# A change to a kernel

A Trainium2 kernel in Tile. Each change is traced through the code before it is run; then its result is given, and at the end why.

## The inputs

From the reference program:

~~~python
D_MODEL = 2048
BATCH = 1
SEQ = 1024
DEPTH = 1
DEC_BATCH = 1
DEC_SEQ = 64
PAST_LEN = 256
CHUNK = 64
N_META = 16
D_CONV_BR = 1024
CONV_A_W = 3
N_HEADS = 8
HEAD_DIM = 128
D_DELTA = N_HEADS * HEAD_DIM
D_QKV = 3 * D_DELTA
CONV_QKV_W = 4
D_MIX = D_CONV_BR + D_DELTA
PROJ_SIZES = (D_CONV_BR, D_CONV_BR, D_CONV_BR, D_CONV_BR, D_QKV, D_DELTA, N_HEADS, N_HEADS)
D_PROJ = sum(PROJ_SIZES)
PROJ_CUTS = [int(c) for c in np.cumsum(PROJ_SIZES)[:-1]]
EPS = 1e-6
kernel_name = "hymba_conv_gdn_stream_step"
_drawn_inputs = setup_inputs
def setup_inputs(seed: int = 0) -> dict:
    key = jax.random.key(seed)
    ks = jax.random.split(key, 16)
    f32 = jnp.float32
    nrm = jax.random.normal
    x_prompt = nrm(ks[0], (BATCH, SEQ, D_MODEL), f32)
    x_sample = nrm(ks[1], (DEC_BATCH, DEC_SEQ, D_MODEL), f32)
    state_conv_a = nrm(ks[2], (DEPTH, DEC_BATCH, CONV_A_W - 1, D_CONV_BR), f32)
    state_conv_qkv = nrm(ks[3], (DEPTH, DEC_BATCH, CONV_QKV_W - 1, D_QKV), f32)
    state_delta = 0.1 * nrm(ks[4], (DEPTH, DEC_BATCH, N_HEADS, HEAD_DIM, HEAD_DIM), f32)
    meta_tokens = nrm(ks[5], (N_META, D_MODEL), f32)
    norm_w = 1.0 + 0.02 * nrm(ks[6], (DEPTH, D_MODEL), f32)
    w_in = nrm(ks[7], (DEPTH, D_MODEL, D_PROJ), f32) * (D_MODEL ** -0.5)
    conv_a_w = nrm(ks[8], (DEPTH, CONV_A_W, D_CONV_BR), f32) * (CONV_A_W ** -0.5)
    conv_qkv_w = nrm(ks[9], (DEPTH, CONV_QKV_W, D_QKV), f32) * (CONV_QKV_W ** -0.5)
    a_log = jnp.log(jax.random.uniform(ks[10], (DEPTH, N_HEADS), f32, 1.0, 16.0))
    dt0 = jnp.exp(jax.random.uniform(ks[11], (DEPTH, N_HEADS), f32, math.log(1e-3), math.log(1e-1)))
    dt_bias = dt0 + jnp.log(-jnp.expm1(-dt0))
    o_norm_w = 1.0 + 0.02 * nrm(ks[12], (DEPTH, HEAD_DIM), f32)
    w_out = nrm(ks[13], (DEPTH, D_MIX, D_MODEL), f32) * (D_MIX ** -0.5)
    final_norm_w = 1.0 + 0.02 * nrm(ks[14], (D_MODEL,), f32)
    return {"x_prompt": x_prompt, "x_sample": x_sample,
            "state_conv_a": state_conv_a, "state_conv_qkv": state_conv_qkv, "state_delta": state_delta,
            "meta_tokens": meta_tokens, "norm_w": norm_w, "w_in": w_in, "conv_a_w": conv_a_w,
            "conv_qkv_w": conv_qkv_w, "a_log": a_log, "dt_bias": dt_bias, "o_norm_w": o_norm_w,
            "w_out": w_out, "final_norm_w": final_norm_w}
def setup_inputs(seed=0):
    import zlib
    import numpy as np
    out = dict(_drawn_inputs(seed))
    spreads = {}
    factors = {}
    for name, (base, spread) in spreads.items():
        noise = np.random.default_rng([zlib.crc32(name.encode()), seed]).standard_normal(out[name].shape)
        drawn = base * np.exp(spread * noise) if base else spread * noise
        out[name] = __import__('jax').numpy.asarray(drawn.astype(out[name].dtype))
    for name, factor in factors.items():
        out[name] = (out[name] * factor).astype(out[name].dtype)
    return out
~~~

## The kernel

This version passes the check below. Parts that the changes do not touch are left out, as marked.

~~~python
from collections import deque
from contextlib import ExitStack
import concourse.bass as bass
import concourse.tile as tile
from concourse import mybir
from concourse._compat import with_exitstack
F32 = mybir.dt.float32
F32R = mybir.dt.float32r
BF16 = mybir.dt.bfloat16
I32 = mybir.dt.int32
AF = mybir.ActivationFunctionType
ALU = mybir.AluOpType
PSUM = bass.MemoryType.PSUM
DRAM = bass.MemoryType.DRAM
P = 128
D = 2048
NK = D // P
NM = 16
NS = 64
NP_ = 1024
NH = 8
NCH = 9
NG = 3 * NH
EPS = 1e-6
BIG = 1e4
PIECES = ((0, 336), (336, 384), (720, 384))
PW = 384
KQ, QQ, VQ, ZQ = 0, 1, 2, 3
AB, AC, AX, AZ = 0, 1, 2, 3
C_ID, C_MS, C_MT, C_M32, C_RS, C_RM = 0, 128, 256, 384, 512, 513
NC1 = 514
C_TRI, C_TRI0, C_ONE, C_ONES, C_ONEM = 0, 128, 256, 384, 512
NC2 = 640
K_CW, K_CA, K_SQ, K_SA, K_NW, K_OW, K_AL, K_DT = 0, 96, 120, 192, 208, 224, 225, 233
NKP = 241
class Timed:
    def __init__(self, eng, clk, key, fixed, per):
        self._e, self._c, self._k, self._f, self._p = eng, clk, key, fixed, per
    def __getattr__(self, name):
        fn = getattr(self._e, name)
        def call(out, *a, **k):
            n = 1
            for d in out.shape[1:]:
                n *= d
            c = self._c
            c[self._k] = max(c[self._k], c["pe"]) + self._f + n * self._p
            return fn(out, *a, **k)
        return call
@with_exitstack
def hymba_kernel(ctx: ExitStack, tc: tile.TileContext, hT, x_prompt, x_sample, w_in, w_ba, w_out, cst1, cst2, par,
                 s_delta, fnw, y_p, y_s, o_ca, o_cq, o_dp, o_ds):
    nc = tc.nc
    clk = {"pe": 0.0, "dve": 0.0, "act": 0.0}
    V = Timed(nc.vector, clk, "dve", 0.09, 0.00104)
    S = Timed(nc.scalar, clk, "act", 0.2, 0.00083)
    G, T, Q = nc.gpsimd, nc.tensor, nc.sync
    def mm(out, lhsT, rhs, start, stop):
        n = 1
        for d in rhs.shape[1:]:
            n *= d
        if lhsT.dtype == F32R:
            clk["pe"] += max(n / 2400 + 0.003, 0.107)
        else:
            clk["pe"] += 4 * max(n, lhsT.shape[1]) / 2400
        T.matmul(out, lhsT, rhs, start=start, stop=stop)
    def tr(out, in_, idn):
        clk["pe"] += 0.105
        T.transpose(out, in_, idn)
    dram = ctx.enter_context(tc.tile_pool(name="dram", bufs=1, space=DRAM))
    scr = [[[dram.tile([P, PW], F32, tag=f"s{h}{w}{p}", name=f"scr{h}{w}{p}") for p in range(3)] for w in range(4)]
           for h in range(NH)]
    yscr = [[dram.tile([P, PW], F32, tag=f"y{t}{p}", name=f"yscr{t}{p}") for p in range(3)] for t in range(16)]
    gscr = dram.tile([NH * NCH, P], F32, tag="gscr", name="gscr")
    e_in, e_out = ([dram.tile([1, 61952], F32, tag=f"{n}{i}", name=f"{n}{i}") for i in range(4)]
                   for n in ("e_in", "e_out"))
    knd, atd, qsd = ([dram.tile([P, 3, P], F32, tag=f"{n}{i}", name=f"{n}{i}") for i in range(NG)]
                     for n in ("knd", "atd", "qsd"))
    btd = [dram.tile([64, 3, 64], F32, tag=f"btd{i}", name=f"btd{i}") for i in range(NG)]
    kmd = [dram.tile([P, P], F32, tag=f"kmd{i}", name=f"kmd{i}") for i in range(NH)]
    def strided(t, dims):
        return bass.AP(t.tensor, t.offset, dims)
    def whole(t):
        return strided(t, [[416, P], [4448, 3], [1, P]])
    def blocks(t):
        return strided(t, [[4448, 12], [416, 32], [1, 32]])
    cpool = ctx.enter_context(tc.tile_pool(name="cpool", bufs=1))
    big = ctx.enter_context(tc.tile_pool(name="big", bufs=4))
    wpool = ctx.enter_context(tc.tile_pool(name="wpool", bufs=2))
    pj = ctx.enter_context(tc.tile_pool(name="pj", bufs=4, space=PSUM))
    mix = ctx.enter_context(ExitStack())
    cv = mix.enter_context(tc.tile_pool(name="cv", bufs=2))
    def const(shape, name, dt=F32):
        return cpool.tile(shape, dt, tag=name, name=name)
    pk = const([P, NKP], "pk")
    Q.dma_start(pk, par)
    cst = const([P, NC1], "cst")
    ident = cst[:, C_ID:C_ID + P]
    cah = const([P, 24], "cah")
    owh = const([P, 1], "owh")
    st_q = const([P, 24, 2, 3], "st_q")
    st_a = const([P, 8, 2, 2], "st_a")
    rs0 = const([P, PIECES[0][1]], "rs0")
    gc = const([P, NH, NCH], "gc")
    hb = const([P, NH, NCH], "hb")
    nb = const([P, NH, NCH], "nb")
    nbeg = const([P, NH, NCH], "nbeg")
    kds = const([P, NH, NCH], "kds")
    kdm = const([P, NH], "kdm")
    egl = const([P, NH, NCH], "egl")
    egs = const([P, NH], "egs")
    def rsqrt(y, t, v):
        V.tensor_scalar(t.bitcast(I32), v.bitcast(I32), 1, None, ALU.logical_shift_right)
        V.tensor_scalar(y.bitcast(I32), t.bitcast(I32), -1, 0x5F3759DF, ALU.mult, ALU.add)
        for _ in range(3):
            V.tensor_tensor(t, y, y, ALU.mult)
            V.scalar_tensor_tensor(t, t, -0.5, v, ALU.mult, ALU.mult)
            V.scalar_tensor_tensor(y, t, 1.5, y, ALU.add, ALU.mult)
    def rsqrt_of(pool, v, n, tag):
        y = pool.tile([P, n], F32, tag=tag + "y", name=tag + "y")
        t = pool.tile([P, n], F32, tag=tag + "t", name=tag + "t")
        rsqrt(y, t, v)
        return y
    big0 = big.tile([P, NK, 672], F32R, tag="big0", name="x0", bufs=1)
    xh, xl = [big0[:, :, 0:336]], [big0[:, :, 336:672]]
    raws = [big.tile([P, NK, PW], F32, tag="big", name=f"raw{p}") for p in (0, 1)]
    def x_tiles(p):
        for o, name in ((xh, "xh"), (xl, "xl")):
            o.append(big.tile([P, NK, PW], F32R, tag="big", name=f"{name}{p}"))
    x_tiles(1)
    convs = deque()
    gens = []
    done = set()
    state, scales, inv_done, pool_free = {}, {}, {}, [0.0]
    running = {}
    def step(it):
        try:
            d = next(it[1])
        except StopIteration:
            return False
        it[0] = max(clk.values()) + (d or 0.0)
        return True
    def pump():
        moved = True
        while moved:
            moved = False
            for k in list(running):
                if running[k][0] <= clk["pe"]:
                    moved = True
                    if not step(running[k]):
                        del running[k]
        while convs and clk["dve"] - clk["pe"] < 0.7:
            if not step(convs[0]):
                convs.popleft()
    def flush_convs():
        while convs:
            if not step(convs[0]):
                convs.popleft()
    class Weights:
        def __init__(self, specs, shape, *places):
            self.specs, self.shape, self.places = specs, shape, places
            self.bufs = [sum(p[2][i] for p in places) for i in range(2)]
            self.ahead = self.bufs[1]
            self.i = self.n_load = self.n_split = 0
            self.raw, self.out = deque(), deque()
        def room(self, i, kind, dt=F32R):
            pool, tag, bufs = self.places[i % len(self.places)]
            return pool.tile(self.shape, dt, tag=tag + kind, name="w" + kind, bufs=bufs[kind != "r"])
        def load(self):
            wr = self.room(self.n_load, "r", F32)
            Q.dma_start(wr, self.specs[self.n_load])
            self.raw.append(wr)
            self.n_load += 1
        def split(self):
            while self.n_load < min(self.n_split + self.bufs[0], len(self.specs)):
                self.load()
            wr = self.raw.popleft()
            wh = self.room(self.n_split, "h")
            S.copy(wh, wr)
            wl = self.room(self.n_split, "l")
            V.tensor_tensor(wl, wr, wh.bitcast(F32), ALU.subtract)
            self.out.append((wh, wl))
            self.n_split += 1
        def get(self):
            while self.n_split < min(self.i + self.ahead, len(self.specs)):
                self.split()
            self.i += 1
            return self.out.popleft()
    halo = {}
    def keep(w, src, i=0):
        t = cv.tile([P, 3], F32, tag=f"halo{w}{i}", name="halo", bufs=1)
        halo[w, i] = t[:, :src.shape[1]]
        V.tensor_copy(halo[w, i], src)
    def cvt(name, tag="raw"):
        return cv.tile([P, 387 if tag == "raw" else PW], F32, tag=tag, name=name,
                       bufs={"raw": 3, "acc": 2, "ac": 3}[tag])
    def taps(out, raw, n, w, width):
        V.tensor_scalar(out[:, :n], raw[:, 0:n], w[:, 0:1], None, ALU.mult)
        V.scalar_tensor_tensor(out[:, :n], raw[:, 1:1 + n], w[:, 1:2], out[:, :n], ALU.mult, ALU.add)
        yield
        for j in range(2, width):
            V.scalar_tensor_tensor(out[:, :n], raw[:, j:j + n], w[:, j:j + 1], out[:, :n], ALU.mult, ALU.add)
    def z_tile(h, p, ps):
        t = cvt("th")
        if p == 0:
            zr = cvt("zr")
            V.tensor_tensor(zr[:, :320], ps[:, 16:336], rs0[:, 16:336], ALU.mult)
            S.activation(t[:, :320], zr[:, :320], AF.Tanh, scale=0.5)
            yield
            o = cvt("zo", "acc")
            V.scalar_tensor_tensor(o[:, 0:64], t[:, 0:64], 1.0, zr[:, 0:64], ALU.add, ALU.mult)
            V.scalar_tensor_tensor(o[:, P:PW], t[:, 64:320], 1.0, zr[:, 64:320], ALU.add, ALU.mult)
            V.memset(o[:, 64:P], 0.0)
        else:
            o = cvt("zo", "acc")
            S.activation(t[:, :PW], ps[:, :PW], AF.Tanh, scale=0.5)
            V.scalar_tensor_tensor(o, t[:, :PW], 1.0, ps[:, :PW], ALU.add, ALU.mult)
            yield
        Q.dma_start(scr[h][ZQ][p], o)
        done.add((ZQ, h, p))
    def b_tile(h, w, p, ps):
        t24 = {QQ: 0, KQ: 8, VQ: 16}[w] + h
        raw = cvt("raw")
        if p == 0:
            n = 339
            m0 = 12 if w == QQ else 0
# ... lines 226 to 241 left out
        acc = cvt("acc", "acc")
# ... lines 243 to 318 left out
    def post(kind, i, w, p, ps):
        if kind == "a":
            g = a_tile(i, w, p, ps)
        elif w == ZQ:
            g = z_tile(i, p, ps)
        else:
            g = b_tile(i, w, p, ps)
        it = [0.0, g]
        if step(it):
            convs.append(it)
    TILE0 = {("a", AB): 0, ("a", AC): 8, ("a", AX): 16, ("a", AZ): 24,
             ("b", QQ): 32, ("b", KQ): 40, ("b", VQ): 48, ("b", ZQ): 56}
    SKIP = {("a", AB): 16, ("a", AC): 14, ("a", AX): 14, ("a", AZ): 16,
            ("b", QQ): 12, ("b", KQ): 0, ("b", VQ): 0, ("b", ZQ): 16}
    ALLP = (0, 1, 2)
    AORD = (AC, AX, AZ, AB)
    jobs = [("a", j, w, (p,)) for p in ALLP for j in (0, 1) for w in AORD]
    NFIRST = len(jobs) // 3
# ... lines 337 to 341 left out
    YORD = [k for k in range(NK) if k not in (7, 15)] + [15, 7]
    stream = [None]
    def project(js, first=lambda k: None):
        ps = {}
        for j in js:
            for p in j[3]:
                ps[j[:3] + (p,)] = pj.tile([P, 512], F32, tag="pj", name=f"pj{p}")
# ... lines 349 to 362 left out
    def project_all(n):
        for _ in range(n):
            for key, ps in project([jobs.pop(0)]).items():
                post(*key, ps)
    with ExitStack() as pro:
        xs = pro.enter_context(tc.tile_pool(name="xs", bufs=1))
        pp = pro.enter_context(tc.tile_pool(name="pp", bufs=1, space=PSUM))
        one = xs.tile([P, P], F32, tag="one", name="one")
        V.memset(one, 1.0)
        W = stream[0] = Weights(chunks[:12 * NFIRST], [P, 4, P], (wpool, "w", (2, 2)), (xs, "p", (2, 2)))
        def x_load(o, p, k, n):
            a, m = PIECES[p]
            Q.dma_start(o[:, :, :m], hT[:, k:k + n, a:a + m])
        def x_pair(p, i):
            n = PIECES[p][1]
            if p < 2:
                return raws[p][:, 2 * i:2 * i + 2, :n]
            t = xs.tile([P, 2, PW], F32, tag="xr", name="xr", bufs=3)
            x_load(t, p, 2 * i, 2)
            return t
        def x_square(t, acc, i, eng):
            n = t.shape[2]
            d = acc if i == 0 else xs.tile([P, 2, PW], F32, tag="sq", name="sq", bufs=2)
            if eng is S:
                S.activation(d[:, :, :n], t, AF.Square)
            else:
                eng.tensor_tensor(d[:, :, :n], t, t, ALU.mult)
            if i:
                G.tensor_tensor(acc[:, :, :n], acc[:, :, :n], d[:, :, :n], ALU.add)
        def x_rstd(p, acc, out):
            n = PIECES[p][1]
            ps = pp.tile([P, 512], F32, tag="pp", name="ssx")
# ... lines 395 to 399 left out
            v = xs.tile([P, 3], F32, tag="v", name="v")
# ... lines 401 to 405 left out
            dg = xs.tile([P, 3, P], F32, tag="dg", name="dg")
# ... lines 407 to 409 left out
            ps = pp.tile([P, 512], F32, tag="pp", name="rsx")
# ... lines 411 to 414 left out
        def x_split(p, i, t):
            for j in range(2):
                k, n = 2 * i + j, t.shape[2]
                w = pk[:, K_NW + k:K_NW + k + 1]
                S.activation(xh[p][:, k, :n], t[:, j], AF.Copy, scale=w)
                V.scalar_tensor_tensor(xl[p][:, k, :n], t[:, j], w, xh[p][:, k, :n].bitcast(F32), ALU.mult,
                                       ALU.subtract)
        def x_later(p):
            acc = xs.tile([P, 2, PW], F32, tag="acc", name="sqa")
            ahead = deque()
            for i in range(NK):
                while len(ahead) < (3 if p == 2 else 1) and i + len(ahead) < NK:
                    ahead.append(x_pair(p, (i + len(ahead)) % 8))
                t = ahead.popleft()
# ... lines 429 to 432 left out
                if i == 8:
                    yield X_LAG[1]
                    rsb = xs.tile([P, PW], F32, tag="rsb", name="rsb")
# ... lines 436 to 438 left out
                        x_tiles(2)
                G.tensor_tensor(t, t, rsb[:, None, :].to_broadcast([P, 2, PW]), ALU.mult)
                yield X_LAG[5]
                x_split(p, i - 8, t)
        X_LAG = (0.1, 2.6, 0.0, 3.4, 0.0, 1.8)
        for i in range(0, NK, 2):
            if i < 4 or i % 4 == 0:
                W.load()
            x_load(raws[0][:, i:i + 2, :], 0, i, 2)
        Q.dma_start(cst, cst1)
        V.tensor_scalar(cah, pk[:, K_CA:K_CA + 24], 0.5, None, ALU.mult)
        V.tensor_scalar(owh, pk[:, K_OW:K_OW + 1], 0.5, None, ALU.mult)
        acc = xs.tile([P, 2, PW], F32, tag="acc", name="sqa")
        split = set()
        def first(kc):
            if kc in split:
                return
            split.add(kc)
            for i in (kc // 2, kc // 2 + 1):
                if i < 3:
                    x_square(x_pair(0, i), acc, i, G)
                x_split(0, i, x_pair(0, i))
        W.ahead = 1
        held = project([jobs.pop(0), jobs.pop(0)], first)
        W.ahead = 4
        for j in range(3, 8):
            x_square(x_pair(0, j), acc, j, S)
        held.update(project([jobs.pop(0)]))
        for _ in x_rstd(0, acc, rs0):
            pass
        for k in range(0, NK, 4):
            x_load(raws[1][:, k:k + 4, :], 1, k, 4)
        running["x1"] = [0.0, x_later(1)]
        def posts(kc):
            if kc == 4:
                for key, ps in held.items():
                    post(*key, ps)
        for key, ps in project([jobs.pop(0)], posts).items():
            post(*key, ps)
        project_all(NFIRST - 4)
        for p in (1, 2):
            while running:
                clk["pe"] += 0.5
                pump()
            if p == 1:
                running["x2"] = [0.0, x_later(2)]
            project_all(NFIRST)
    stream[0] = Weights(chunks[12 * NFIRST:], [P, 4, P], (wpool, "w", (2, 2)))
    with ExitStack() as pro:
        xs = pro.enter_context(tc.tile_pool(name="gate", bufs=1))
        pp = pro.enter_context(tc.tile_pool(name="pg", bufs=2, space=PSUM))
        wb = xs.tile([P, NK, 16], F32, tag="wb", name="wb")
        Q.dma_start(wb, w_ba)
        project_all(1)
        wbs = xs.tile([P, NK, 32], F32R, tag="wbs", name="wbs")
        S.copy(wbs[:, :, 0:16], wb)
        V.tensor_tensor(wbs[:, :, 16:32], wb, wbs[:, :, 0:16].bitcast(F32), ALU.subtract)
        lg = xs.tile([32, NCH * P], F32, tag="lg", name="lg")
        V.memset(lg[:, 80:P], 0.0)
        for p in range(3):
            a, n = PIECES[p]
            ps = pj.tile([P, 512], F32, tag="pj", name="pjb")
            for k in range(NK):
                mm(ps[:32, :n], wbs[:, k, :], xh[p][:, k, :n], k == 0, False)
                mm(ps[:32, :n], wbs[:, k, :], xl[p][:, k, :n], False, k == NK - 1)
                pump()
            if p == 0:
                for d, s, m in ((0, 16, 64), (64, 0, 16), (P, 80, 256)):
                    V.tensor_tensor(lg[:, d:d + m], ps[:32, s:s + m], rs0[:32, s:s + m], ALU.mult)
            else:
                V.tensor_copy(lg[:, p * PW:(p + 1) * PW], ps[:32, :n])
        def gate():
            tl = xs.tile([P, NCH, 32], F32, tag="tl", name="tl")
            for c in range(NCH):
                tp = pp.tile([P, P], F32, tag="pp", name="tp")
                tr(tp[:, :32], lg[:, c * P:(c + 1) * P], ident[:32, :32])
                V.tensor_copy(tl[:, c, :], tp[:, :32])
                yield 0.0
            def t72(name):
                return xs.tile([P, NH, NCH], F32, tag=name, name=name)
            lb, la = t72("lb"), t72("la")
            for o, c0 in ((lb, 0), (la, 8)):
                V.tensor_tensor(o, tl[:, :, c0:c0 + 8].rearrange("p c h -> p h c"),
                                tl[:, :, 16 + c0:24 + c0].rearrange("p c h -> p h c"), ALU.add)
            th = t72("th")
            S.activation(th, lb, AF.Tanh, scale=0.5)
            V.tensor_scalar(hb, th, 0.25, 0.25, ALU.mult, ALU.add)
            V.tensor_scalar(nb, th, -0.5, -0.5, ALU.mult, ALU.add)
            V.tensor_tensor(la, la, pk[:, K_DT:K_DT + 8, None].to_broadcast([P, NH, NCH]), ALU.add)
            ab = t72("ab")
            S.activation(ab, la, AF.Abs)
            S.activation(ab, ab, AF.Exp, scale=-1.0)
            yield 0.3
            den, s1, s2, po = t72("den"), t72("s1"), t72("s2"), t72("po")
            V.tensor_scalar(den, ab, 2.0, None, ALU.add)
            V.reciprocal(den, den)
            V.tensor_tensor(s1, ab, den, ALU.mult)
            V.tensor_tensor(s2, s1, s1, ALU.mult)
            V.tensor_scalar(po, s2, 2.0 / 19, None, ALU.mult)
            yield 0.3
            for m in range(17, 1, -2):
                V.scalar_tensor_tensor(po, po, 2.0 / m, s2, ALU.add, ALU.mult)
            yield 0.5
            V.scalar_tensor_tensor(po, po, 2.0, s1, ALU.add, ALU.mult)
            V.scalar_tensor_tensor(po, la, 0.0, po, ALU.max, ALU.add)
            ea = xs.tile([P, 8], F32, tag="ea", name="ea")
            S.activation(ea, pk[:, K_AL:K_AL + 8], AF.Exp)
            V.tensor_scalar(ea, ea, -1.0, None, ALU.mult)
            g = t72("g")
            V.tensor_tensor(g, po, ea[:, :, None].to_broadcast([P, NH, NCH]), ALU.mult)
            c2 = xs.tile([P, NC2], F32, tag="c2", name="c2")
            Q.dma_start(c2, cst2)
            yield 2.8
            def summed(col, c0, c1):
                o = pp.tile([P, NH, NCH], F32, tag="pp", name="sm")
                mm(o[:, :, c0:c1], c2[:, col:col + P], g[:, :, c0:c1], True, True)
                return o[:, :, c0:c1]
            V.tensor_copy(gc[:, :, 0:1], summed(C_TRI0, 0, 1))
            V.tensor_copy(gc[:, :, 1:], summed(C_TRI, 1, NCH))
            gl, glm = t72("gl"), xs.tile([P, NH, 1], F32, tag="glm", name="glm")
            V.tensor_copy(gl[:, :, 0:1], summed(C_ONES, 0, 1))
            V.tensor_copy(glm, summed(C_ONEM, 0, 1))
            V.tensor_copy(gl[:, :, 1:], summed(C_ONE, 1, NCH))
            yield 0.3
            tp = pp.tile([P, P], F32, tag="pp", name="tp")
            tr(tp[:72, :], gc.rearrange("p h c -> p (h c)"), ident)
            gr = xs.tile([72, P], F32, tag="gr", name="gr")
            V.tensor_copy(gr, tp[:72, :])
            Q.dma_start(gscr, gr)
            yield 0.3
            S.activation(egl, gl, AF.Exp)
            V.tensor_copy(egs, egl[:, :, 0])
            eg = t72("eg")
            S.activation(eg, gc, AF.Exp)
            V.tensor_tensor(nbeg, eg, nb, ALU.mult)
            V.tensor_tensor(gl, gl, gc, ALU.subtract)
            V.tensor_scalar(gl, gl, 0.0, None, ALU.min)
            S.activation(kds, gl, AF.Exp)
            yield 0.3
            V.tensor_scalar(kds[:, :, 0], kds[:, :, 0], cst[:, C_RS:C_RS + 1], None, ALU.mult)
            V.tensor_tensor(glm, glm, gc[:, :, 0:1], ALU.subtract)
            V.tensor_scalar(glm, glm, 0.0, None, ALU.min)
            S.activation(kdm, glm[:, :, 0], AF.Exp)
            V.tensor_scalar(kdm, kdm, cst[:, C_RM:C_RM + 1], None, ALU.mult)
        running["gate"] = [0.0, gate()]
        project_all(1)
        while running:
            clk["pe"] += 0.5
            pump()
    done.add("gate")
    net = ExitStack()
    dn = net.enter_context(tc.tile_pool(name="dn", bufs=1))
    pd = net.enter_context(tc.tile_pool(name="pd", bufs=3, space=PSUM))
    po_ = net.enter_context(tc.tile_pool(name="po", bufs=1, space=PSUM))
    def tmp(name, tag, bufs, shape=(P, 3, P)):
        return dn.tile(list(shape), F32, tag=tag, name=name, bufs=bufs)
    def psd(name):
        return pd.tile([P, 4, P], F32, tag="pd", name=name)
    b32 = dn.tile([P, 3, P], F32, tag="b32", name="b32")
    b64 = dn.tile([P, 3, P], F32, tag="b64", name="b64")
    V.memset(b32, 0.0)
    V.memset(b64, 0.0)
    for e in e_out:
        Q.dma_start(whole(e), b32)
    def part(t, r, c, n):
        return bass.AP(t.tensor, t.offset + 416 * r + c, [[416, n], [4448, 3], [1, n]])
    def dn_front(h, p):
        f = 3 * h + p
        kq = tmp("kq", "kq", 1, (P, 3, 2, P))
        for i, w in ((0, KQ), (1, QQ)):
            Q.dma_start(kq[:, :, i, :], scr[h][w][p].rearrange("p (c t) -> p c t", t=P))
        gr = tmp("gr", "gr", 1)
        r0 = h * NCH + 3 * p
        Q.dma_start(gr, gscr[None, r0:r0 + 3, :].to_broadcast([P, 3, P]))
        yield 2.1
        c3 = slice(3 * p, 3 * p + 3)
        ss = dn.tile([P, 6], F32, tag="ss", name="ss", bufs=2)
        jk = dn.tile([P, P], BF16, tag="jk", name="jk")
        pq_ = psd("psq")
        for c in range(3):
            tr(pq_[:, c, :], kq[:, c, 1, :], ident)
        for c in range(3):
            S.activation(jk, pq_[:, c, :], AF.Square, accum_out=ss[:, 3 + c:4 + c])
        yield 0.0
        pk_ = psd("psk")
        for c in range(3):
            tr(pk_[:, c, :], kq[:, c, 0, :], ident)
        for c in range(3):
            S.activation(jk, pk_[:, c, :], AF.Square, accum_out=ss[:, c:c + 1])
        V.tensor_scalar(ss, ss, 4 * EPS, None, ALU.add)
        rq = rsqrt_of(dn, ss, 6, "rq")
        cq = scales[f] = dn.tile([P, 12], F32, tag="cq", name="cq", bufs=6)
        V.tensor_scalar(cq[:, 0:3], rq[:, 3:6], float(P) ** -0.5, None, ALU.mult)
        V.tensor_tensor(cq[:, 3:6], hb[:, h, c3], rq[:, 0:3], ALU.mult)
        V.tensor_tensor(rq[:, 3:6], rq[:, 0:3], rq[:, 0:3], ALU.mult)
        V.tensor_tensor(cq[:, 6:9], nbeg[:, h, c3], rq[:, 3:6], ALU.mult)
        V.tensor_tensor(cq[:, 9:12], nb[:, h, c3], rq[:, 3:6], ALU.mult)
        kn = tmp("kn", "kn", 1)
        V.tensor_tensor(kn, pk_[:, 0:3, :], kds[:, h, c3, None].to_broadcast([P, 3, P]), ALU.mult)
        Q.dma_start(knd[f], kn)
        if p == 0:
            km = dn.tile([P, P], F32, tag="km", name="km")
            V.tensor_scalar(km, pk_[:, 0, :], kdm[:, h:h + 1], None, ALU.mult)
            Q.dma_start(kmd[h], km)
        yield 0.0
        bm = tmp("bm", "bm", 1)
        for c in range(3):
            cc = 3 * p + c
            V.scalar_tensor_tensor(bm[:, c, :], gr[:, c, :], gc[:, h, cc:cc + 1], cst[:, C_MS:C_MS + P], ALU.subtract,
                                   ALU.max)
        S.activation(bm, bm, AF.Exp, scale=-1.0)
        at = tmp("at", "at", 1)
        for c in range(3):
            cc = 3 * p + c
            V.scalar_tensor_tensor(at[:, c, :], gr[:, c, :], gc[:, h, cc:cc + 1], cst[:, C_MT:C_MT + P], ALU.subtract,
                                   ALU.min)
        S.activation(at, at, AF.Exp)
        S.activation(gr, gr, AF.Exp)
        if p == 0:
            V.memset(bm[64:P, 0, 0:64], 0.0)
            V.memset(at[0:64, 0, 64:P], 0.0)
        yield 0.0
        bt = tmp("bt", "bt", 1, (64, 3, 64))
        for c in range(3):
            pm = psd("psm")
            mm(pm[:, 0:2, :], kq[:, c, 0, :], kq[:, c, :, :], True, True)
            V.scalar_tensor_tensor(bm[:, c, :], pm[:, 0, :], cq[:, 9 + c:10 + c], bm[:, c, :], ALU.mult, ALU.mult)
            V.tensor_tensor(bt[:, c, :], pm[0:64, 0, 64:P], at[0:64, c, 64:P], ALU.mult)
            V.tensor_tensor(at[:, c, :], pm[:, 1, :], at[:, c, :], ALU.mult)
            yield 0.0
        V.tensor_tensor(kq[:, :, 1, :], kq[:, :, 1, :], gr, ALU.mult)
        yield 0.2
        Q.dma_start(whole(e_in[f % 4]), bm)
        Q.dma_start(btd[f], bt)
        Q.dma_start(atd[f], at)
        Q.dma_start(qsd[f], kq[:, :, 1, :])
    def inverse(g):
        eT = dn.tile([24, 32, 32], F32, tag="eT", name="eT")
        sl = [(2 * g + i) % 4 for i in range(2)]
        for i, e in enumerate(sl):
            G.dma_start(eT[12 * i:12 * i + 12], blocks(e_in[e]))
        G.memset(eT.rearrange("m a b -> m (a b)")[:, 0:1024:33], 1.0)
        tm = dn.tile([24, 240], F32, tag="tm", name="tm")
        for j in range(1, 31):
            n = 31 - j
            t = tm[:, 0:n * j].rearrange("m (i r) -> m i r", r=j)
            G.tensor_tensor(t, eT[:, j + 1:32, j:j + 1].to_broadcast([24, n, j]),
                            eT[:, j:j + 1, 0:j].to_broadcast([24, n, j]), ALU.mult)
            G.tensor_tensor(eT[:, j + 1:32, 0:j], eT[:, j + 1:32, 0:j], t, ALU.add)
        for i, e in enumerate(sl):
            G.dma_start(blocks(e_out[e]), eT[12 * i:12 * i + 12])
        pool_free[0] = inv_done[g] = max(clk["pe"] + EL[0], pool_free[0]) + EL[1]
    EL = (5.0, 40.0)
    def dn_fronts():
        for f in range(NG):
            h, p = divmod(f, 3)
            while f % 2 == 0 and f - backs[0] >= 4:
                yield 1.0
            while not {(KQ, h, p), (QQ, h, p)} <= done:
                yield 1.0
            yield from dn_front(h, p)
            if f % 2:
                inverse(f // 2)
    def dn_backs():
        for f in range(NG):
            h, p = divmod(f, 3)
            while f // 2 not in inv_done or not {(VQ, h, p), (ZQ, h, p)} <= done:
                yield 1.0
            if inv_done[f // 2] > clk["pe"]:
                yield inv_done[f // 2] - max(clk.values())
            yield from dn_back(h, p)
            backs[0] += 1
    def dn_back(h, p):
        f = 3 * h + p
        cq = scales.pop(f)
        tn = tmp("tn", "tn", 1)
        Q.dma_start(tn, whole(e_out[f % 4]))
        for r in (32, 96):
            Q.dma_start(b32[r:r + 32, :, r - 32:r], part(e_in[f % 4], r, r - 32, 32))
        vT = tmp("vT", "tb", 2)
        Q.dma_start(vT.rearrange("p c t -> p (c t)"), scr[h][VQ][p])
        kq = tmp("kq", "kqb", 1, (P, 3, 2, P))
        Q.dma_start(kq[:, :, 0, :], scr[h][KQ][p].rearrange("p (c t) -> p c t", t=P))
        Q.dma_start(b64[0:64, :, 64:P], btd[f])
        kn = tmp("kn", "knb", 1)
        Q.dma_start(kn, knd[f])
        if p == 0:
            km = dn.tile([P, P], F32, tag="kmb", name="km")
            Q.dma_start(km, kmd[h])
            s = dn.tile([P, P], F32, tag="s", name="s0", bufs=2)
            Q.dma_start(s, s_delta[h])
            state[h] = s
        at = tmp("at", "atb", 1)
        Q.dma_start(at, atd[f])
        Q.dma_start(kq[:, :, 1, :], qsd[f])
        yield 2.5
        ti = tmp("ti", "ti", 1)
        V.transpose(ti.rearrange("p c t -> p (c t)"), tn.rearrange("p c t -> p (c t)"))
        yield 0.3
        px = psd("psx")
        for c in range(3):
            mm(px[:, c, :], b32[:, c, :], ti[:, c, :], True, True)
        x = tmp("x", "tb", 2)
        S.copy(x, px[:, 0:3, :])
        yield 0.3
        py = psd("psy")
        for c in range(3):
            mm(py[:, c, :], tn[:, c, :], x[:, c, :], True, True)
        V.tensor_tensor(ti, ti, py[:, 0:3, :], ALU.add)
        pv = psd("psv")
        for c in range(3):
            tr(pv[:, c, :], vT[:, c, :], ident)
        vb = tmp("vb", "vb", 1)
        V.tensor_tensor(vb, pv[:, 0:3, :], cq[:, 3:6, None].to_broadcast([P, 3, P]), ALU.mult)
        zg = tmp("zg", "tb", 2)
        Q.dma_start(zg.rearrange("p c t -> p (c t)"), scr[h][ZQ][p])
        yield 0.3
        po = po_.tile([P, 4, P], F32, tag="po", name="po")
        for c in range(3):
            cc = 3 * p + c
            s = state[h]
            pr = psd("psr")
            r = dn.tile([P, P], F32, tag="u", name="r", bufs=2)
            if cc == 0:
                mm(pr[0:64, 0, :], kq[:, c, 0, 0:64], s, True, True)
                V.tensor_copy(r[64:128], vb[64:128, 0, :])
                V.scalar_tensor_tensor(r[0:64], pr[0:64, 0, :], cq[0:64, 6:7], vb[0:64, 0, :], ALU.mult, ALU.add)
            else:
                mm(pr[:, 0, :], kq[:, c, 0, :], s, True, True)
                V.scalar_tensor_tensor(r, pr[:, 0, :], cq[:, 6 + c:7 + c], vb[:, c, :], ALU.mult, ALU.add)
            yield 0.25
            pu = psd("psu")
            mm(pu[:, 0, :], ti[:, c, :], r, True, True)
            u = dn.tile([P, P], F32, tag="u1", name="u1", bufs=1)
            S.copy(u, pu[:, 0, :])
            yield 1.05
            pu = psd("psu")
            mm(pu[:, 0, :], b64[:, c, :], u, True, True)
            V.scalar_tensor_tensor(r[64:128], pu[64:128, 0, :], cq[64:128, 9 + c:10 + c], r[64:128], ALU.mult,
                                   ALU.add)
            yield 0.25
            pu = psd("psu")
            mm(pu[:, 0, :], ti[:, c, :], r, True, True)
            u = dn.tile([P, P], F32, tag="u", name="u", bufs=2)
            S.copy(u, pu[:, 0, :])
            yield 1.05
            pn = psd("psn")
            mm(pn[:, 0, :], kn[:, c, :], u, True, True)
            if cc == 0:
                mm(pn[:, 1, :], km, u, True, True)
            sn = dn.tile([P, P], F32, tag="s", name="sn", bufs=2)
            if cc == 0:
                so = dn.tile([P, P], F32, tag="u", name="so", bufs=2)
                V.scalar_tensor_tensor(so, s, egs[:, h:h + 1], pn[:, 0, :], ALU.mult, ALU.add)
                Q.dma_start(o_ds[h], so)
                S.copy(sn, pn[:, 1, :])
            else:
                V.scalar_tensor_tensor(sn, s, egl[:, h, cc:cc + 1], pn[:, 0, :], ALU.mult, ALU.add)
            mm(po[:, c, :], at[:, c, :], u, True, False)
            mm(po[:, c, :], kq[:, c, 1, :], s, False, True)
            state[h] = sn
            yield 0.2
        if p == 2:
            Q.dma_start(o_dp[h], state[h])
        ss = dn.tile([P, 3], F32, tag="so2", name="so2", bufs=2)
        jk = dn.tile([P, P], BF16, tag="jk", name="jk")
        for c in range(3):
            S.activation(jk, po[:, c, :], AF.Square, accum_out=ss[:, c:c + 1])
        V.tensor_tensor(ss, ss, cq[:, 0:3], ALU.mult)
        V.scalar_tensor_tensor(ss, ss, 1.0 / P, cq[:, 0:3], ALU.mult, ALU.mult)
        V.tensor_scalar(ss, ss, EPS, None, ALU.add)
        ro = rsqrt_of(dn, ss, 3, "ro")
        V.tensor_tensor(ro, ro, cq[:, 0:3], ALU.mult)
        on = tmp("on", "tb", 2)
        V.tensor_tensor(on, po[:, 0:3, :], ro[:, :, None].to_broadcast([P, 3, P]), ALU.mult)
        yield 3.2
        pot = psd("pot")
        for c in range(3):
            tr(pot[:, c, :], on[:, c, :], ident)
        V.scalar_tensor_tensor(zg, pot[:, 0:3, :], owh, zg, ALU.mult, ALU.mult)
        if p == 0:
            Q.dma_start(yscr[8 + h][0][:, 0:64], zg[:, 0, 0:64])
            Q.dma_start(yscr[8 + h][0][:, 64:320], zg[:, 1:3, :].rearrange("p c t -> p (c t)"))
        else:
            Q.dma_start(yscr[8 + h][p], zg.rearrange("p c t -> p (c t)"))
        done.add(("y", 8 + h, p))
    backs = [0]
    running["front"] = [0.0, dn_fronts()]
    running["back"] = [0.0, dn_backs()]
    project_all(len(jobs) - 12)
    ys, hres = {}, {}
    rows = [[(NS, x_sample, y_s) if 3 * p + t == 0 else
             (P, x_prompt[(3 * p + t - 1) * P:(3 * p + t) * P, :], y_p[(3 * p + t - 1) * P:(3 * p + t) * P, :])
             for t in range(3)] for p in range(3)]
    def y_tiles(p):
        if p == 1:
            y0, yh = None, big.tile([P, NK, PW], F32R, tag="big", name="yh1")
        else:
            y0 = big.tile([P, NK, 672], F32R, tag="big0", name=f"yh{p}", bufs=1)
            yh, yl = y0[:, :, 0:PW], y0[:, :, 256:640]
        if p:
            yl = big.tile([P, NK, PW], F32R, tag="big", name=f"yl{p}")
        ys[p] = (yh, yl, y0)
    def y_loads(p, order, room, depth):
        m = 320 if p == 0 else PW
        ahead = deque()
        for i, k in enumerate(order):
            while len(ahead) < depth and i + len(ahead) < NK:
                j = order[i + len(ahead)]
                while ("y", j, p) not in done:
                    yield 1.0
                yr = room()
                Q.dma_start(yr[:, :m], yscr[j][p][:, :m])
                ahead.append(yr)
            if i == 0:
                yield 2.5
            yr = ahead.popleft()
            yh, yl, _ = ys[p]
            if p == 0:
                S.copy(yh[:, k, 0:64], yr[:, 0:64])
                S.copy(yh[:, k, P:PW], yr[:, 64:320])
                V.tensor_tensor(yh[:, k, 64:P], yr[:, 0:64], yh[:, k, 0:64].bitcast(F32), ALU.subtract)
                V.tensor_tensor(yl[:, k, P:PW], yr[:, 64:320], yh[:, k, P:PW].bitcast(F32), ALU.subtract)
            else:
                S.copy(yh[:, k, :], yr)
                V.tensor_tensor(yl[:, k, :], yr, yh[:, k, :].bitcast(F32), ALU.subtract)
            ready[p] += 1
            yield 0.1
    ready = [0, 0, 0]
    def h_tile(p):
        hres[p] = big.tile([P, 3, D], F32, tag="big", name=f"hres{p}")
    def h_load(p, t, n):
        ns = slice(n * 512, (n + 1) * 512)
        r, src, _ = rows[p][t]
        Q.dma_start(hres[p][:r, t, ns], src[:, ns])
    def products(o, p, t, k, wh, wl, first, last):
        yh, yl = ys[p][:2]
        ts = slice(t * P, (t + 1) * P)
        mm(o, yh[:, k, ts], wh, first, False)
        if p or t:
            mm(o, yl[:, k, ts], wh, False, False)
        mm(o, yh[:, k, ts], wl, False, last)
    def block(p, n, weights, order):
        pool = pj if n % 2 else pj2
        ps = [pool.tile([P, 512], F32, tag="pj", name=f"po{t}") for t in range(3)]
        for i, k in enumerate(order):
            wh, wl = weights(i)
            for t in range(3):
                products(ps[t], p, t, k, wh, wl, i == 0, i == NK - 1)
            if i in (4, 7, 10):
                h_load(p, i // 3 - 1, n)
            pump()
        return ps
    project_all(len(jobs) - 1)
    while running:
        clk["pe"] += 0.5
        pump()
    net.close()
    ob = ctx.enter_context(tc.tile_pool(name="ob", bufs=1, side="right"))
    pj2 = ctx.enter_context(tc.tile_pool(name="pj2", bufs=4, space=PSUM))
    W = Weights([w_out[n, k] for p in range(3) for n in range(4) for k in (range(NK) if p or n else YORD)
                 if p < 2 or n < 3], [P, 512], (ob, "wo", (5, 4)))
    yroom = lambda: ob.tile([P, PW], F32, tag="yr", name="yr", bufs=3)
# ... lines 902 to 908 left out
    def late(i):
        return W.get()
    def first_weights(i):
        while ready[0] < min(i + 2, NK):
            step(y0)
        return W.get()
# ... lines 915 to 919 left out
    of = ctx.enter_context(tc.tile_pool(name="of", bufs=1))
    fw = of.tile([P, D], F32, tag="fw", name="fw")
    def evac(p, t, n, ps, ssq):
        ns = slice(n * 512, (n + 1) * 512)
        r, hr = rows[p][t][0], hres[p]
        if r == NS:
            sl = of.tile([NS, 512], F32, tag="sl", name="sl")
            S.copy(sl, ps[NS:P, :])
            V.tensor_tensor(hr[:NS, t, ns], ps[:NS, :], hr[:NS, t, ns], ALU.add)
            V.tensor_tensor(hr[:NS, t, ns], hr[:NS, t, ns], sl, ALU.add)
        else:
            V.tensor_tensor(hr[:, t, ns], ps, hr[:, t, ns], ALU.add)
        jk = of.tile([P, 512], BF16, tag="jk", name="jk")
        S.activation(jk[:r], hr[:r, t, ns], AF.Square, accum_out=ssq[:r, t, n:n + 1])
    def finish(p, t, ssq, spread=0):
        r, _, dst = rows[p][t]
        hr = hres[p]
        sv = of.tile([P, 1], F32, tag="sv", name="sv", bufs=2)
        if r < P:
            V.memset(sv, 1.0)
        V.tensor_reduce(sv[:r], ssq[:r, t, :], mybir.AxisListType.X, ALU.add)
        V.tensor_scalar(sv, sv, 1.0 / D, EPS, ALU.mult, ALU.add)
        ri = rsqrt_of(of, sv, 1, "rf")
# ... lines 943 to 953 left out
    FIN = 0.6
    last = []
    def after(p, ssq):
# ... lines 957 to 961 left out
        else:
            y0 = ys[2][2]
            wa = big.tile([P, 12, 512], F32R, tag="big", name="wa")
            wb = big.tile([P, 12, 512], F32R, tag="big", name="wb")
            for k in range(NK):
                wr = ob.tile([P, 512], F32, tag="wq", name="wq", bufs=2)
# ... lines 968 to 978 left out
    for p in range(3):
        ssq = of.tile([P, 3, 4], F32, tag="ssq", name="ssq", bufs=2)
# ... lines 981 to 987 left out
        for n in range(4):
            if p == 2 and n == 3:
                while running:
                    clk["pe"] += 0.5
                    pump()
                for t in range(3):
                    h_load(p, t, n)
                for t in range(3):
                    ps = pj.tile([P, 512], F32, tag="pj", name=f"po{t}")
# ... lines 997 to 1009 left out
        if p < 2:
            while running:
                clk["pe"] += 0.5
                pump()
# ... lines 1014 to 1019 left out
    same = (seg[:, None] == seg[None, :]) & (seg[:, None] < 2)
# ... lines 1021 to 1034 left out
def kernel(**inputs):
# ... lines 1036 to 1039 left out
    def cols(v, n):
        v = v.reshape(-1, n, P)
        return np.ascontiguousarray(v.transpose(2, 1, 0)).reshape(P, -1)
# ... lines 1043 to 1059 left out
    for name, v in ins.items():
        v = np.ascontiguousarray(v)
        arrays[f"in_{name}"] = v
        args.append(nc.dram_tensor(f"in_{name}", v.shape, mybir.dt.from_np(v.dtype), kind="ExternalInput").ap())
    for name, shape in outs:
        args.append(nc.dram_tensor(f"out_{name}", shape, F32, kind="ExternalOutput").ap())
    with tile.TileContext(nc) as tc:
        with tc.manual_schedule(engines={mybir.EngineType.DVE}):
            hymba_kernel(tc, *args)
    r = run_bass_kernel_spmd(nc, [arrays], core_ids=[0]).results[0]
# ... lines 1070 to 1076 left out
~~~

## The check

Each version is built for the chip and then run in the instruction-level simulator with its race detector on. The run must end, and the outputs must be finite and agree with the reference within bounds. A version can fail by a data race, a semaphore race, a deadlock, NaN or inf, wrong values, a read of memory that it has not written, or a refusal by the build. The simulator fills memory that was never written with NaN and refuses most reads of bytes that still belong to an earlier tile. Tile gives a tile its slot at its first write; tiles of one tag take their slots in the order in which the code first writes them, while other ready work may be reordered; a deadlock over slots is found when the kernel is built.

## Change 1, to the kernel above

~~~diff
--- before.py
+++ after.py
@@ -71,7 +71,7 @@
            for h in range(NH)]
     yscr = [[dram.tile([P, PW], F32, tag=f"y{t}{p}", name=f"yscr{t}{p}") for p in range(3)] for t in range(16)]
     gscr = dram.tile([NH * NCH, P], F32, tag="gscr", name="gscr")
-    e_in, e_out = ([dram.tile([1, 61952], F32, tag=f"{n}{i}", name=f"{n}{i}") for i in range(4)]
+    e_in, e_out = ([dram.tile([1, 61952], F32, tag=f"{n}{i}", name=f"{n}{i}") for i in range(6)]
                    for n in ("e_in", "e_out"))
     knd, atd, qsd = ([dram.tile([P, 3, P], F32, tag=f"{n}{i}", name=f"{n}{i}") for i in range(NG)]
                      for n in ("knd", "atd", "qsd"))
@@ -587,6 +587,7 @@
             pump()
     done.add("gate")
     net = ExitStack()
+    net.enter_context(tc.manual_schedule(engines={mybir.EngineType.SP}))
     dn = net.enter_context(tc.tile_pool(name="dn", bufs=1))
     pd = net.enter_context(tc.tile_pool(name="pd", bufs=3, space=PSUM))
     po_ = net.enter_context(tc.tile_pool(name="po", bufs=1, space=PSUM))
@@ -668,13 +669,13 @@
             yield 0.0
         V.tensor_tensor(kq[:, :, 1, :], kq[:, :, 1, :], gr, ALU.mult)
         yield 0.2
-        Q.dma_start(whole(e_in[f % 4]), bm)
+        Q.dma_start(whole(e_in[f % 6]), bm)
         Q.dma_start(btd[f], bt)
         Q.dma_start(atd[f], at)
         Q.dma_start(qsd[f], kq[:, :, 1, :])
     def inverse(g):
         eT = dn.tile([24, 32, 32], F32, tag="eT", name="eT")
-        sl = [(2 * g + i) % 4 for i in range(2)]
+        sl = [(2 * g + i) % 6 for i in range(2)]
         for i, e in enumerate(sl):
             G.dma_start(eT[12 * i:12 * i + 12], blocks(e_in[e]))
         G.memset(eT.rearrange("m a b -> m (a b)")[:, 0:1024:33], 1.0)
@@ -692,7 +693,7 @@
     def dn_fronts():
         for f in range(NG):
             h, p = divmod(f, 3)
-            while f % 2 == 0 and f - backs[0] >= 4:
+            while f % 2 == 0 and f - backs[0] > 4:
                 yield 1.0
             while not {(KQ, h, p), (QQ, h, p)} <= done:
                 yield 1.0
@@ -712,9 +713,9 @@
         f = 3 * h + p
         cq = scales.pop(f)
         tn = tmp("tn", "tn", 1)
-        Q.dma_start(tn, whole(e_out[f % 4]))
+        Q.dma_start(tn, whole(e_out[f % 6]))
         for r in (32, 96):
-            Q.dma_start(b32[r:r + 32, :, r - 32:r], part(e_in[f % 4], r, r - 32, 32))
+            Q.dma_start(b32[r:r + 32, :, r - 32:r], part(e_in[f % 6], r, r - 32, 32))
         vT = tmp("vT", "tb", 2)
         Q.dma_start(vT.rearrange("p c t -> p (c t)"), scr[h][VQ][p])
         kq = tmp("kq", "kqb", 1, (P, 3, 2, P))
~~~

### Trace

1. The hunks, in order.
- Hunk 1: `e_in` and `e_out` grow from 4 to 6 DRAM tiles of `[1, 61952]` F32, with new tags `e_in4`, `e_in5`, `e_out4`, `e_out5`.
- Hunk 2: `tc.manual_schedule(engines={SP})` is entered on `net`, nested inside the outer DVE one; it touches the order of `Q` DMAs until `net.close()`.
- Hunk 3: the `bm` store goes to `e_in[f % 6]`.
- Hunk 3, further down: `sl` in `inverse` uses `% 6`, for the read of `e_in` and the write of `e_out`.
- Hunk 4: the throttle becomes `f - backs[0] > 4`; it touches how many `cq` tiles (tag `cq`, `bufs=6`) and ring entries are live.
- Hunk 5: `dn_back` reads `e_out[f % 6]` and `e_in[f % 6]`.

2. Shapes. The largest offset of `whole` is 416·127 + 4448·2 + 127 = 61855, under 61952. For `blocks` it is 4448·11 + 416·31 + 31 = 61855. The new tiles have that same size, so both patterns stay inside them.

3. Do writer and reader indices agree? `inverse(f // 2)` runs at odd f, so 2g+i covers f−1 and f.
- f=0,1: stores to 0,1; g=0 has `sl` = [0,1]; the backs read 0,1.
- f=4,5: entries 4,5; g=2 has [4,5].
- f=6,7: entries 0,1; g=3 has [6%6, 7%6] = [0,1].
- f=22,23: entries 4,5; g=11 has [22%6, 23%6] = [4,5].

No `% 4` index into these lists remains in the printed code.

4. Who writes the new tiles before the first read? `tn` loads `whole(e_out[..])`, more than `blocks` writes. The loop `for e in e_out: Q.dma_start(whole(e), b32)` iterates over the list, so it zeroes all six. It is traced after `V.memset(b32, 0.0)` and before any `dn_back` writes `b32`.

For `e_in`, block m = 4c+b lies at 4448·(4c+b) + 416i + j. In `whole`, row 32b+i gives 416·32b = 13312b = 4448·3b − 32b, and column 32b+j adds 32b back. A diagonal block (b, c) therefore sits at 4448·(3b+c) + 416i + j. The numbering is m = 3b+c rather than 4c+b, and all 12 blocks lie inside what `whole` writes. `part(e, r, r-32, 32)` is rows r..r+31, columns r−32..r−1, also inside. Front f writes these bytes before `inverse` and back f are traced.

5. Is a ring entry overwritten before its back has read it? An even front f starts when f − `backs[0]` ≤ 4, so backs 0..f−5 are fully traced, because `backs[0] += 1` follows `yield from dn_back`.
- Front f writes the entry last used by f−6, and front f+1 the entry of f−5. Both backs are finished.
- f=6 needs `backs[0]` ≥ 2 and reuses entries 0,1, read by backs 0,1.
- f=12 needs 8 and reuses the entries of fronts 6,7.
- f=22 needs 18 and reuses those of 16,17.

`inverse` overwrites the same two `e_out` entries, so the same bound protects them. The old form gave `backs[0]` ≥ f−3 against reuse of f−4 and f−3; the new ring has no gap in trace order. The patterns are built on `t.tensor` of pool tiles, so each read and later write carries a tracked dependency. That tracking orders them, not the queue: the Trainium skill, "DMA: Bandwidth & Descriptors", states that two DMAs on one queue are not ordered without a completion wait.

6. Does `cq` run out of slots? It is the only SBUF tile handed from front to back, through `scales[f]`. With `backs[0]` = f−4 and front f+1 running, the live tiles are f−4..f+1, which is six, equal to `bufs=6`.
- Fronts 0..5 can run with `backs[0]` = 0 and take six slots.
- Front 6 takes the seventh tile after back 1 is traced; only back 0's release is needed.
- Front 7 needs back 1's release, also traced earlier.
- Front 23 needs back 17's, given by `backs[0]` ≥ 18.

The last reader, `V.tensor_tensor(ro, ro, cq[:, 0:3], ALU.mult)`, precedes the new first write in DVE order. `knd`, `atd`, `qsd` and `btd` have `NG` entries and are never reused.

7. Does the new interleaving break shared tags? Front and back share `pd` (3 slots) and `jk`.
- Front: `pq_` and `pk_` are consumed before the next `yield`, as is each `pm`.
- Back: `px`, `py`, `pv`, `pr`, `pu`, `pn` and `pot` all have their readers traced before the next `yield`.
- The front writes its `jk` in two segments, the back in one, and `po` belongs to the backs alone.

No `pd` tile is live across a switch, so no `pd` slot request waits on a later-traced reader. `eT` and `tm` (one slot each) are finished inside `inverse`, which never yields.

8. Can the generators stall at trace time? Front f waits for back f−5. That back needs `inv_done[(f-5)//2]`, set after front f−5, plus the V and Z projections. The throttle is looser than before, so the chain advances. The job order that sets `done` is left out (lines 337 to 341, with `project`, `a_tile` and `b_tile` partly).

9. Can a fixed SP order close a cycle? If SP issues in trace order, as DVE does, a cycle needs an instruction that waits on one traced later. Data dependencies point backward, so only slot waits matter. The SP first writes are checked one by one.
- `kq`, `gr`: the previous front's readers, ending with `Q.dma_start(qsd[f], kq[:, :, 1, :])`, are traced earlier.
- `tn`, `kqb`, `knb`, `kmb`, `atb`: the previous back is complete.
- `tb` (2 slots): `vT`, `x`, then `zg`, loaded after `tr(pv.., vT..)`; `on` needs `x` freed, read by `py` earlier. The next `vT` needs the old `on` or the old `zg` freed; the readers of both, the `yscr` stores included, were traced before.
- `s` (2 slots): `s0` follows the previous head's `o_dp` store; only one state tile is live at each new first write.
- Weight loads: `load` fills up to `n_split + 2`, and the raw tile being replaced had its copy and subtract traced in the earlier `split`.

Tiles of one tag are first written in code order, so ScalarE, TensorE and GpSimd cannot take a slot out of turn. No forward wait appears.

10. Scope of the nested context. It is entered first on `net`, so it exits last, after the pools `po`, `pd` and `dn`. The Trainium skill does not say how nested manual schedules combine. Whether DVE stays fixed or not, steps 6, 7 and 9 rest on backward dependencies. No semaphore is written by hand, and no operand, engine or SBUF size changes.

11. Weighing. No fault is certain. The riskiest new access is the sixth live `cq` tile together with the reuse of entry (f+1) % 6. The line `while f % 2 == 0 and f - backs[0] > 4` closes both, exactly matching `bufs=6` and the ring of six. The remaining risk is a build-time deadlock or refusal from the fixed SP order meeting lines that are left out. The forecast is a pass.

Verdict before the run: it passes the check (chance of passing: 80 in 100).

### Result

The version deadlocked.

~~~text
DeadlockException: Deadlock detected!
Tile hres0_19868 (needed by I-19992, InstDMACopy from kernel.py::874) is waiting for a slot of tag 'big' of pool 'big' (bufs=4); all of that tag's slots are held by xh1_354, xh2_1520, xl1_355, xl2_1521.
Tile zo_3967 (needed by I-3968, InstTensorScalarPtr from kernel.py::47) is waiting for a slot of tag 'acc' of pool 'cv' (bufs=2); all of that tag's slots are held by zo_3927, zo_3931.
If the tiles on a line above must be live at the same time, raise bufs= for their tag or give some of them another tag.
  line 1067, in kernel: with tile.TileContext(nc) as tc:
~~~

## Trying a fix

The SP line names `hres0`, first written by `h_load` (I-19992); its four `big` slots belong to `xh1`, `xl1`, `xh2` and `xl2`, which the projections still read. The DVE line names `zo_3967`; both `acc` slots belong to `zo_3927` and `zo_3931`, whose release needs stores on `Q`. So SP most likely took the `hres0` load some 16000 instructions early and never issued those stores. The hunk on `net` set this off: it chains SP DMAs only until `net.close()`. Its first links wait for `V.memset(b32, 0.0)`, the free weight loads inside are held behind them, and `h_load`, traced after the close, is unchained and needs only a slot. A repair has to put the later SP DMAs behind the same chain. Entering the context on `ctx` does so; naming DVE too keeps DVE fixed however nesting combines.

~~~diff
--- before.py
+++ after.py
@@ -588,5 +588,5 @@
     done.add("gate")
     net = ExitStack()
-    net.enter_context(tc.manual_schedule(engines={mybir.EngineType.SP}))
+    ctx.enter_context(tc.manual_schedule(engines={mybir.EngineType.DVE, mybir.EngineType.SP}))
     dn = net.enter_context(tc.tile_pool(name="dn", bufs=1))
     pd = net.enter_context(tc.tile_pool(name="pd", bufs=3, space=PSUM))
~~~

Every SP DMA traced from the `net` section to the end now follows its predecessors, so no `hres0` load can be taken before the stores that free `acc`. The printed SP-written tiles of the output phase reuse slots whose readers are traced earlier. The new risks are the left-out lines of that phase, the unknown effect of naming DVE twice, and a second slot deadlock inside the `net` section that the first one hid. A pass is somewhat more likely than not. Chance of passing: 66 in 100.

The patched version deadlocked.

~~~text
DeadlockException: Deadlock detected!
Tile zo_3967 (needed by I-3968, InstTensorScalarPtr from kernel.py::47) is waiting for a slot of tag 'acc' of pool 'cv' (bufs=2); all of that tag's slots are held by zo_3927, zo_3931.
If the tiles on a line above must be live at the same time, raise bufs= for their tag or give some of them another tag.
  line 1067, in kernel: with tile.TileContext(nc) as tc:
~~~

### A second try, on top of the first

The `hres0` line is gone, but the stall on `zo_3967` remains: the first try mended at most a companion of the fault. The numbers fit one `ZQ` job over three pieces. `post` runs each generator to its first `yield`. Piece 0 stops before its `zo`; pieces 1 and 2 write `zo_3927` and `zo_3931`, filling `acc` (bufs=2), and stop before their stores. `convs` is first in, first out, so piece 0 resumes first: it writes `zo_3967` and traces its store ahead of theirs. With SP unordered, those later-traced stores could go first. The fixed SP order puts them behind the store of `zo_3967`, which needs a slot they free: a cycle, which step 9 missed. The repair must trace each store before piece 0 resumes; dropping the `yield` does so without another buffer.

~~~diff
--- before.py
+++ after.py
@@ -215,5 +215,4 @@
             S.activation(t[:, :PW], ps[:, :PW], AF.Tanh, scale=0.5)
             V.scalar_tensor_tensor(o, t[:, :PW], 1.0, ps[:, :PW], ALU.add, ALU.mult)
-            yield
         Q.dma_start(scr[h][ZQ][p], o)
         done.add((ZQ, h, p))
~~~

Pieces 1 and 2 now trace their stores right after writing `zo`, inside `post`, so neither holds an `acc` slot behind the store of piece 0. The `yield` for piece 0 keeps `z_tile` a generator, and `step` already handles one that ends at once. No space is added. The same slip could sit in the left-out parts of `a_tile` and `b_tile`, or a slot wait of the output phase could show under the longer SP order. A pass is likelier than not. Chance of passing: 66 in 100.

The patched version passed the check.

The run confirms the cycle in `z_tile`, and dropping the `yield` cures it; the patched version was not run on a chip. The first try supposed that SP took the `hres0` load early and so never issued the stores; the second deadlock, in which no `hres0` load is reported, shows that the stores are held back without it. The first try's wider `manual_schedule` stays, fixing SP beyond `net.close()`, and no run shows that it is needed. "The repair must trace each store" overstates: a third `acc` slot would also break this cycle. The job over three pieces is inferred, since the job list is left out.

## Why change 1 failed

The rule that decides the case comes from the code and the messages: on a queue held to trace order, a store that frees a slot must not be traced behind a store whose own tile needs that slot. Before the change SP was free to issue the later-traced stores of pieces 1 and 2 early, and that alone protected `z_tile`; its forward wait was already there. The `hres0` line was a companion: it went with the longer SP order while the deadlock stayed.

On a chip. The build stops while the instructions are being ordered, so no program exists and nothing reaches a chip.

The trace in hindsight. Step 9 had the right test, an instruction that waits on one traced later, and then narrowed it: "The SP first writes are checked one by one." That covers tiles SP fills. It leaves out tiles that a compute engine fills and an SP store releases. Pool `cv` was never visited, although `project_all(len(jobs) - 12)` and its `convs` run inside `net`.

The printed `project_all` posts all pieces of a job with no `pump()` between them, and `cvt` and `z_tile` print the rest. So "No forward wait appears" is false, as is step 10's claim that step 9 rests on backward dependencies. Step 11 ranked the `cq` slots and the reuse of ring entries as the riskiest access, yet the patched version keeps those hunks. It did name a build-time deadlock from the fixed SP order, but tied it to lines that are left out, while the tiles and stores that meet in `z_tile` are printed. Step 4 opens with a false numbering, `m = 4c+b`, and corrects it itself to `m = 3b+c`; the other numbers of steps 2 to 6 recount correctly.

To carry over. When a change pins a DMA queue to trace order, check every tag whose slot is freed by a store on that queue within the scope. Count the tiles written before a `yield` against `bufs`, and see whether a new tile's write and store are traced ahead of the store that frees its slot.
